# A change to a kernel

A Trainium2 kernel in raw Bass for eight cores. Each change is traced through the code before it is run; then its result is given, and at the end why.

## The inputs

From the reference program:

~~~python
D_MODEL = 1024
BATCH = 8
SEQ = 2048
DEPTH = 1
CHUNK = 128
A_GROUPS = 8
A_GROUP_DIM = D_MODEL // A_GROUPS
A_WIDTH = A_GROUPS * A_GROUP_DIM
B_HEADS = 16
B_HEAD_DIM = D_MODEL // B_HEADS
B_WIDTH = B_HEADS * B_HEAD_DIM
DILATED_PATTERNS = ((128, 1), (512, 4), (2048, 16))
N_BRANCHES = 2
D_FF = 4 * D_MODEL
EPS = 1e-6
IN_SPLITS = (A_WIDTH, 2 * A_WIDTH, 2 * A_WIDTH + B_WIDTH, 2 * A_WIDTH + 2 * B_WIDTH,
             2 * A_WIDTH + 3 * B_WIDTH, 2 * A_WIDTH + 3 * B_WIDTH + D_MODEL)
IN_COLS = 2 * A_WIDTH + 3 * B_WIDTH + N_BRANCHES * D_MODEL
kernel_name = "hybrid_gmlp_dilated_alibi_block"
def setup_inputs(seed: int = 0) -> dict:
    key = jax.random.key(seed)
    ks = jax.random.split(key, 20)
    f32 = jnp.float32
    def nrm(k, shape, scale):
        return jax.random.normal(k, shape, f32) * scale
    def gain(k, n):
        return 1.0 + nrm(k, (DEPTH, n), 0.02)
    return {
        "x": nrm(ks[0], (BATCH, SEQ, D_MODEL), 1.0),
        "norm_mix_pre": gain(ks[1], D_MODEL),
        "w_in": nrm(ks[2], (DEPTH, D_MODEL, IN_COLS), D_MODEL ** -0.5),
        "b_gate": nrm(ks[3], (DEPTH, N_BRANCHES, D_MODEL), 0.02),
        "ln_v_g": gain(ks[4], A_WIDTH),
        "ln_v_b": nrm(ks[5], (DEPTH, A_WIDTH), 0.02),
        "w_s": nrm(ks[6], (DEPTH, A_GROUPS, CHUNK, CHUNK), 0.5 * CHUNK ** -0.5),
        "b_s": 1.0 + nrm(ks[7], (DEPTH, A_GROUPS, CHUNK), 0.02),
        "w_a_proj": nrm(ks[8], (DEPTH, A_WIDTH, D_MODEL), A_WIDTH ** -0.5),
        "w_b_proj": nrm(ks[9], (DEPTH, B_WIDTH, D_MODEL), B_WIDTH ** -0.5),
        "w_out": nrm(ks[10], (DEPTH, D_MODEL, D_MODEL), D_MODEL ** -0.5),
        "norm_mix_post": gain(ks[11], D_MODEL),
        "norm_ffn_pre": gain(ks[12], D_MODEL),
        "w_ff1": nrm(ks[13], (DEPTH, D_MODEL, D_FF), D_MODEL ** -0.5),
        "w_ff2": nrm(ks[14], (DEPTH, D_FF, D_MODEL), D_FF ** -0.5),
        "norm_ffn_post": gain(ks[15], D_MODEL),
    }
~~~

## The kernel

This version passes the check below. Parts that the changes do not touch are left out, as marked.

~~~python
import math
from contextlib import ExitStack
import numpy as np
import ml_dtypes
import concourse.bass as bass
import concourse.mybir as mybir
from concourse.bass_utils import run_bass_kernel_spmd
F32 = mybir.dt.float32
BF16 = mybir.dt.bfloat16
AF = mybir.ActivationFunctionType
ALU = mybir.AluOpType
EPS = 1e-6
SEQ = 2048
DM = 1024
NCORES = 8
NHP = 8
class Key:
    __slots__ = ("name", "ivs", "rows", "lastw", "readers", "over")
    def __init__(self, name, ivs, rows):
        self.name, self.ivs, self.rows = name, ivs, rows
        self.lastw = None
        self.readers = []
        self.over = []
def _overlap(a, b):
    if a.rows[0] >= b.rows[1] or b.rows[0] >= a.rows[1]:
        return False
    i = j = 0
    while i < len(a.ivs) and j < len(b.ivs):
        if a.ivs[i][0] < b.ivs[j][1] and b.ivs[j][0] < a.ivs[i][1]:
            return True
        if a.ivs[i][1] <= b.ivs[j][1]:
            i += 1
        else:
            j += 1
    return False
def _covers(a, b):
    if a.rows[0] > b.rows[0] or a.rows[1] < b.rows[1]:
        return False
    i = 0
    for lo, hi in b.ivs:
        while i < len(a.ivs) and a.ivs[i][1] < hi:
            i += 1
        if i >= len(a.ivs) or a.ivs[i][0] > lo:
            return False
    return True
class Buf:
    def __init__(self, P, name, off, shape, dt):
        self.P, self.name, self.off = P, name, off
        self.shape = list(shape)
        self.es = 4 if dt == F32 else 2
        self.t = P.nc.alloc_sbuf_tensor_at("sb_" + name, [128] + self.shape, dt, offset=P.base + off)
        n = self.es
        for s in shape:
            n *= s
        self.size = n
        assert P.base + off + n <= P.nc.sbuf_usable_end, (name, off, n)
        self.cache = {}
    def __getitem__(self, idx):
        return self.t[idx]
    def key(self, *sel, rows=(0, 128)):
        sel = tuple(sel) + (None,) * (len(self.shape) - len(sel))
        c = (sel, rows)
        k = self.cache.get(c)
        if k is None:
            rng = []
            for s, n in zip(sel, self.shape):
                if s is None:
                    rng.append((0, n))
                elif isinstance(s, int):
                    rng.append((s, s + 1))
                else:
                    rng.append(s)
            strides = [1] * len(self.shape)
            for i in range(len(self.shape) - 2, -1, -1):
                strides[i] = strides[i + 1] * self.shape[i + 1]
            ivs = [(0, 1)]
            for (a, b), st, n in zip(rng, strides, self.shape):
                if (a, b) == (0, n):
                    ivs = [(lo * n, hi * n) for lo, hi in ivs]
                else:
                    ivs = [(x * n + a, x * n + b) for lo, hi in ivs for x in range(lo, hi)]
            merged = []
            for lo, hi in sorted(ivs):
                if merged and merged[-1][1] == lo:
                    merged[-1] = (merged[-1][0], hi)
                else:
                    merged.append((lo, hi))
            k = self.P.mkkey(f"{self.name}{sel}", [(self.off + lo * self.es, self.off + hi * self.es) for lo, hi in merged], rows)
            self.cache[c] = k
        return k
# ... lines 91 to 93 left out
class Plan:
    ENGS = ("pe", "act", "dve", "pool", "sp")
    def __init__(self, nc, es):
        self.nc, self.es = nc, es
        self.base = (nc.sbuf_base + 63) // 64 * 64
        self.ops = []
        self.keys = []
        self.named = {}
        self.chan_last = {}
        self.prio = 0.0
    def mkkey(self, name, ivs, rows=(0, 128)):
        k = Key(name, ivs, rows)
        for o in self.keys:
            if _overlap(k, o):
                k.over.append(o)
                o.over.append(k)
        self.keys.append(k)
        return k
    def nkey(self, name):
        k = self.named.get(name)
        if k is None:
            k = self.named[name] = Key(name, [], (0, 128))
        return k
    def bank(self, b):
        return self.nkey(("bank", b))
    def _add(self, eng, fns, cost, reads, writes, prio, nb=0, chan=None, lat=0.0, name=""):
# ... lines 120 to 122 left out
        o.prio = self.prio if prio is None else prio
        o.preds, o.order, o.succ = set(), set(), []
        isdma = nb > 0
        def need(p, raw):
            if p is None or p is o:
                return
            same = p.eng == eng and p.nb == 0 and not isdma
            if same and eng == "pe":
                o.order.add(p)
            else:
                o.preds.add(p)
# ... lines 134 to 159 left out
    def pe(self, mms, reads, banks, prio=None, name=""):
        cost = 0.0
        fns = []
        for (out, l, r, st, sp, n, slow) in mms:
            cost += max(n / 2400.0 + 0.0025, 0.050) * (0.85 if slow else 1.0)
            fns.append(lambda e, out=out, l=l, r=r, st=st, sp=sp:
                       e.matmul(out, lhsT=l, rhs=r, start=st, stop=sp, skip_group_check=True))
        return self._add("pe", fns, cost, reads, [self.bank(b) for b in banks], prio, lat=0.17, name=name)
    def tr(self, outs_ins, ident, reads, banks, prio=None, name=""):
        fns = [lambda e, a=a, b=b: e.transpose(out=a, in_=b, identity=ident) for a, b in outs_ins]
        return self._add("pe", fns, 0.06 * len(fns), reads, [self.bank(b) for b in banks], prio, lat=0.17, name=name)
    def act(self, fn, n, reads, writes, banks=(), prio=None, name="", acc=False):
        return self._add("act", [fn], (0.45 if acc else 0.23) + n / 1370.0, reads, list(writes) + [self.bank(b) for b in banks], prio, lat=0.02, name=name)
    def dve(self, fn, n, reads, writes, banks=(), prio=None, name="", rate=1):
        return self._add("dve", [fn], 0.1 + n / (870.0 * rate), reads, list(writes) + [self.bank(b) for b in banks], prio,
                         lat=0.04, name=name)
    def pool(self, fn, us, reads, writes, prio=None, name=""):
        return self._add("pool", [fn], us, reads, writes, prio, lat=0.05, name=name)
    def dma(self, q, fns, nbytes, chan, reads, writes, prio=None, name="", after=None, lat=2.0):
        if not isinstance(fns, (list, tuple)):
            fns = [fns]
        cost = (0.45 if q != "pool" else 0.7) * len(fns)
        o = self._add(q, list(fns), cost, reads, writes, prio, nb=nbytes, chan=chan, lat=lat, name=name)
        if after is not None:
            o.preds.add(after)
        return o
    def chain(self, ops):
        for a, b in zip(ops, ops[1:]):
            b.order.add(a)
# ... lines 189 to 252 left out
    def emit(self):
        nc = self.nc
        sems = {e: self.es.enter_context(nc.semaphore("s_" + e)) for e in self.ENGS}
        cnt = {e: 0 for e in self.ENGS}
        ccnt = {}
        for o in self.glob:
            if o.nb:
                c = o.chan
                if c not in sems:
                    sems[c] = self.es.enter_context(nc.semaphore("d_" + str(c)))
# ... lines 263 to 288 left out
        def replay(lst, e):
            for it in lst:
                if it[0] == "w":
                    e.wait_ge(it[1], it[2])
                else:
                    o = it[1]
                    for j, fn in enumerate(o.fns):
                        ins = fn(e)
                        if o.nb:
                            ins.then_inc(it[2], 16)
                        elif j == len(o.fns) - 1:
                            ins.then_inc(it[2], 1)
        with nc.Block() as block:
            @block.tensor
            def _(e):
                replay(lists["pe"], e)
            @block.scalar
            def _(e):
                replay(lists["act"], e)
            @block.vector
            def _(e):
                replay(lists["dve"], e)
            @block.gpsimd
            def _(e):
                replay(lists["pool"], e)
            @block.sync
            def _(e):
                replay(lists["sp"], e)
def build_nc():
    nc = bass.Bass("TRN2", target_bir_lowering=False)
    def din(name, shape, dt=F32):
        return nc.dram_tensor(name, list(shape), dt, kind="ExternalInput").ap()
# ... lines 321 to 336 left out
    out_d = nc.dram_tensor("out", [SEQ, DM], F32, kind="ExternalOutput").ap()
    vscr_d = nc.dram_tensor("v_scr", [4, 4, 128, 4, 384], BF16).ap()
    x1_d = nc.dram_tensor("x1_scr", [16, 128, DM], F32).ap()
    w1b_d = nc.dram_tensor("w1_bf", [16, 128, 2048], BF16).ap()
    w1c_d = nc.dram_tensor("w1_comb", [16, 128, 2048], BF16).ap()
    w2b_d = nc.dram_tensor("w2_bf", [4, 128, 8192], BF16).ap()
    w2c_d = nc.dram_tensor("w2_comb", [4, 128, 8192], BF16).ap()
    es = ExitStack()
    P = Plan(nc, es)
    psall = es.enter_context(nc.psum_tensor("pst", [128, 8, 512], F32))
    def ps(b):
        return psall[:, b, :]
    def psr(b, lo, hi):
        return psall[lo:hi, b, :]
    K = 1024
    def buf(name, off, shape, dt=BF16):
        return Buf(P, name, int(off), shape, dt)
    def toks(ap, i):
        c, a = i // 4, i % 4
        return ap.rearrange("(m r) d -> r m d", r=16)[c + 4 * a]
# ... lines 357 to 366 left out
    QT = [buf(f"QT{i}", (112 + 4 * i) * K, [2048]) for i in range(2)]
    KT = [buf(f"KT{i}", (120 + 4 * i) * K, [2048]) for i in range(2)]
# ... lines 369 to 373 left out
    EB = [buf(f"EB{i}", 160 * K + 2560 * i, [2, 640]) for i in range(2)]
# ... lines 375 to 379 left out
    NX, NXN = 8, 4
# ... lines 381 to 389 left out
    P.prio = -2000.0
# ... lines 391 to 398 left out
    def keep(n):
        return P.pe([(ps(2), warm[:, 0:128], warm[:], True, True, 512, False)] * n, [warm.key()], [2], prio=-3000.0)
    seq, gmm = [keep(6)], []
    for hf in range(2):
        gmm.append(P.pe([(ps(6 + hf), ones1[0:1, :], grow[0:1, 512 * hf:512 * hf + 512], True, True, 2048, False)], [ones1.key(), grow.key()],
                        [6 + hf]))
        P.dve(lambda e, hf=hf: e.tensor_copy(out=gbc[:, 512 * hf:512 * hf + 512], in_=ps(6 + hf)), 512, [],
              [gbc.key((512 * hf, 512 * hf + 512))], [6 + hf])
    def load_wqk(hp, prio, after=None):
        d = hp % 2 if hp < NHP - 1 else 2
        P.dma("pool", lambda e: e.dma_start(out=wqk[d][:].rearrange("p k c -> p (k c)"), in_=wqk_d[hp]), 1e6, f"wqk{d}", [],
              [wqk[d].key()], prio=prio, after=after)
    def load_eb(hp, prio, after=None):
        d = hp % 2
        P.dma("sp", lambda e: e.dma_start(out=EB[d][:].rearrange("p a c -> p (a c)"), in_=eb_d[hp]), 0.33e6, f"eb{d}", [], [EB[d].key()],
              prio=prio, after=after)
    def load_wv(pr, prio, after=None):
        d = pr % 2
        P.dma("pool", lambda e: e.dma_start(out=wvb[d][:].rearrange("p k c -> p (k c)"), in_=wv_d[pr]), 1e6, f"wvb{d}", [],
              [wvb[d].key()], prio=prio, after=after)
    nhalf = buf("nhalf", C0 + 1024, [4], F32)
    P.pool(lambda e: e.memset(nhalf[:], -0.5), 0.3, [], [nhalf.key()], prio=-3000)
    XORD = list(range(16))
# ... lines 422 to 431 left out
        P.pool(lambda e, i=i: e.tensor_scalar(out=stat[:, 16 + i:17 + i], in0=stat[:, i:i + 1], scalar1=1.0 / DM, scalar2=EPS, op0=ALU.mult,
                                              op1=ALU.add), 0.25, [ks], [kr], prio=pr)
        P.pool(lambda e, i=i: e.tensor_tensor(out=stat[:, 16 + i:17 + i], in0=stat[:, 16 + i:17 + i], in1=nhalf[:, 0:1], op=ALU.pow), 0.6,
               [kr, nhalf.key()], [kr], prio=pr)
        P.dve(lambda e, b=b, n=n, i=i: e.scalar_tensor_tensor(out=xn[n % NXN][:], in0=xt[b][:], scalar=stat[:, 16 + i:17 + i], in1=gbc[:],
                                                              op0=ALU.mult, op1=ALU.mult), 1024, [kx, kr, gbc.key()], [kn], prio=pr)
# ... lines 438 to 452 left out
        P.dve(lambda e, i=i: e.memset(stg[i][:, :, :, 64:128], 1.0), 2048, [], [stg[i].key()], prio=-1950 + i)
    T = 100.0
    pctr = [0]
    def pbank():
        pctr[0] += 1
        return 6 + pctr[0] % 2
    k0v = [[P.mkkey(f"KT0_{d}w{w}", [(KT0[d].off + 2 * (128 * b + 32 * w), KT0[d].off + 2 * (128 * b + 32 * w + 32)) for b in range(16)])
            for w in range(4)] for d in range(2)]
    def k0key(d, w):
        return k0v[d][w]
    first = []
    def proj_qk(hp, pos, only=range(8)):
# ... lines 465 to 489 left out
    def proj_v(pr, rng, pos):
        d = pr % 2
        for i2 in rng:
            P.prio = pos(i2)
            bk = pbank()
            mms = []
            for u in range(2):
                i = 2 * i2 + u
                for kc in range(8):
                    mms.append((ps(bk)[:, 256 * u:256 * u + 256], hT[:, kc, 128 * i:128 * i + 128], wvb[d][:, kc, :],
                                kc == 0 and u == 0, kc == 7, 256, False))
            first.append(P.pe(mms, [wvb[d].key(), hTt[2 * i2], hTt[2 * i2 + 1]], [bk]))
            o = stg[d][:, 2 * i2:2 * i2 + 2, :, :].rearrange("p t h (s c) -> p (t h) s c", s=3)[:, :, 0:3:2, :]
            P.dve(lambda e, bk=bk, o=o: e.tensor_copy(out=o, in_=ps(bk).rearrange("p (a s c) -> p a s c", a=4, s=2)), 512, [],
                  [stg[d].key((2 * i2, 2 * i2 + 2))], [bk])
            if i2 % 2 == 1:
                q = i2 // 2
                P.dma("sp", lambda e, q=q: e.dma_start(out=vscr_d[pr, q],
                                                       in_=stg[d][:, 4 * q:4 * q + 4, :, :].rearrange("p t h c -> p t (h c)")),
                      393e3, f"vs{d}_{q}", [stg[d].key((4 * q, 4 * q + 4))], [P.nkey(("vscr", pr, q))])
    def load_v(hp, prio):
        d, pr, hh = hp % 2, hp // 2, hp % 2
        src = vscr_d[pr].rearrange("c m a x -> (c m a) x")[:, 192 * hh:192 * hh + 192]
        rd = [P.nkey(("vscr", pr, q)) for q in range(4)]
        s0 = src.rearrange("(c b q) x -> c q b x", c=4, q=32)
        P.dma("sp", [lambda e, c=c: e.dma_start(out=V0[d][32 * c:32 * c + 32, :, :], in_=s0[c]) for c in range(4)], 786e3, f"v0_{d}", rd,
              [V0[d].key()], prio=prio)
        P.dma("sp", lambda e: e.dma_start(out=V1[d][:], in_=src.rearrange("(b p) x -> p b x", p=128)), 786e3, f"v1_{d}", rd, [V1[d].key()],
              prio=prio + 1)
    NCV = [3, 3, 2, 3, 3, 3, 3, 0]
    conv = []
    for g in range(16):
        conv.append(lambda g=g: P.dma("pool", lambda e: e.dma_start(out=w1b_d[g], in_=w1_d[g]), 1e6, f"cv{g % 2}", [],
                                      [P.nkey(("w1b", g))], after=anchor[0]))
    for h in range(4):
        for q in range(4):
            c = slice(2048 * h, 2048 * h + 2048)
            conv.append(lambda q=q, h=h, c=c: P.dma("pool", lambda e: e.dma_start(out=w2b_d[q][:, c], in_=w2_d[q][:, c]), 1e6, f"cv{q % 2}", [],
                                                    [P.nkey(("w2b", q, h))], after=anchor[0]))
    anchor = [None]
    pctr3 = [0]
    sctr, p0ctr, p12ctr, ectr, lctr = [0], [0], [0], [0], [0]
    def view(buf2, rows):
        return buf2[rows, :].rearrange("p (t m) -> p t m", m=128)
    def s_job(hp, p, blocks, prio):
        d = hp % 2
        P.prio = prio
# ... lines 537 to 539 left out
        for n, blk in enumerate(blocks):
            for hh in range(2):
                rows = slice(64 * hh, 64 * hh + 64)
                kv, qv = view(KT[d], rows), view(QT[d], rows)
                if p == 0:
# ... lines 545 to 547 left out
                    n0, nn = 256 * n, 16 * w
                elif p == 1:
                    c, m = blk
                    kk = KT1[d][rows, 512 * c + 128 * m:512 * c + 128 * m + 128]
# ... lines 552 to 559 left out
        W = n0 + nn
        if p == 2:
            ks = [KT[d].key((512 * (blocks[0] // 4), 512 * (blocks[0] // 4) + 512)), QT[d].key((512 * (blocks[0] // 4), 512 * (blocks[0] // 4) + 512))]
        elif p == 1:
            c = blocks[0][0]
            ks = [KT1[d].key((512 * c, 512 * c + 512)), QT[d].key((512 * c, 512 * c + 512))]
# ... lines 566 to 580 left out
        def mul(o, i0, i1, n):
            P.dve(lambda e: e.tensor_tensor(out=o, in0=i0, in1=i1, op=ALU.mult), n, rk, [pt.key()], rate=2, name="mask")
        if p == 2:
            f = lambda t: t[:, :, :].rearrange("p h (a q) -> p h a q", a=4)
# ... lines 585 to 595 left out
        return pt
    def pv_class(hp, c, p0t, p1t, p2t, prio):
        d, pr, hj = hp % 2, hp // 2, hp % 2
        sd = pr % 2
        bks = (4, 5)
        if hp >= 6:
            r = [(4, 5, 7)[(pctr3[0] + j) % 3] for j in range(2)]
            pctr3[0] += 2
            bks = tuple(r)
        if hp == NHP - 1 and c == 3:
            bks = (0, 1)
        P.prio = prio
        first = [True, True]
        def lhs(V, blk, hh):
            return V[:, blk, 64 * hh:64 * hh + 128]
        def out(hh, a0, an, m0, mn):
            o = ps(bks[hh]).rearrange("p (a m) -> p a m", a=4)
            return o[:, a0:a0 + an, m0:m0 + mn]
        for hs in (((0,), (1,)) if hp >= 6 else ((0, 1),)):
            bk = [bks[hh] for hh in hs]
            for j in range(8):
                mms = []
                for blk in (2 * j, 2 * j + 1):
                    w = 16 if blk < 15 else 8
                    for hh in hs:
                        r = p0t[j][:, hh, 256 * (blk % 2) + 4 * w * c:256 * (blk % 2) + 4 * w * c + 4 * w]
                        mms.append((out(hh, 0, 4, 8 * blk, w), lhs(V0[d], blk, hh), r.rearrange("p (a m) -> p a m", a=4), first[hh], False,
                                    4 * w, False))
                        first[hh] = False
                P.pe(mms, [V0[d].key(), p0t[j].key()], bk, name="pv0")
            for n2 in range(2):
                mms = []
                for m in (2 * n2, 2 * n2 + 1):
                    w = 64 if m < 3 else 32
                    for hh in hs:
                        r = p1t[n2][:, hh, 256 * (m % 2):256 * (m % 2) + 4 * w]
                        mms.append((out(hh, 0, 4, 32 * m, w), lhs(V1[d], 4 * c + m, hh), r.rearrange("p (a m) -> p a m", a=4), False, False,
                                    4 * w, False))
                P.pe(mms, [V1[d].key(), p1t[n2].key()], bk, name="pv1")
            mms = []
            for a in range(4):
                for hh in hs:
                    mms.append((ps(bks[hh])[:, 128 * a:128 * a + 128], stg[sd][:, 4 * c + a, hj, 64 * hh:64 * hh + 128],
                                p2t[:, hh, 128 * a:128 * a + 128], False, a == 3, 128, False))
            anchor[0] = P.pe(mms, [stg[sd].key((4 * c, 4 * c + 4)), p2t.key()], bk, name="pv2")
        P.prio = prio - 20
        lr = Lr[lctr[0] % 2]
        lctr[0] += 1
        for hh in range(2):
            lo = 64 * hh
            P.act(lambda e, hh=hh, lo=lo: e.activation(out=lr[lo:lo + 64, :], in_=psr(bks[hh], 64 - lo, 128 - lo), func=AF.Ln), 512, [],
                  [lr.key(rows=(lo, lo + 64))], [bks[hh]], name="ln")
        P.act(lambda e: e.activation(out=lr[:], in_=lr[:], func=AF.Exp, scale=-1.0), 512, [lr.key()], [lr.key()], name="rexp")
        for hh in range(2):
            lo = 64 * hh
            P.dve(lambda e, hh=hh, lo=lo: e.tensor_tensor(out=ybT[lo:lo + 64, hp, 512 * c:512 * c + 512], in0=psr(bks[hh], lo, lo + 64),
                                                          in1=lr[lo:lo + 64, :], op=ALU.mult), 512, [lr.key()],
                  [ybT.key(hp, (512 * c, 512 * c + 512), rows=(lo, lo + 64))], [bks[hh]], name="norm")
    seq += gmm
    for nm in ("w16 t0 w4 t1 w4 t2 w4 t3 w6 k0 t4 q0 t5 w4 t6 v0 t7 v1 k1 t8 q1 t9 t10 v2 t11 v3 k2 t12 q2 t13 t14 v4 t15 v5 "
               "k3 q3 v6 v7").split():
        n = int(nm[1:])
        if nm[0] == "w":
            seq.append(keep(n))
        elif nm[0] == "t":
            seq.append(trs[n])
        elif nm[0] == "v":
            proj_v(0, [n], lambda i: -1980.0 + 20 * i)
            seq.append(first[-1])
        else:
            proj_qk(0, lambda i, n: -1990.0 + 20 * i, [2 * n + (nm[0] == "q")])
            seq.append(first[-1])
    P.chain(seq)
    load_v(0, -1500.0)
    load_eb(0, -1600.0, gate[9])
    for hp in range(NHP):
        b0 = hp * T
        if hp < NHP - 1:
            load_eb(hp + 1, b0 - 10, anchor[0] or gate[15])
            if hp < NHP - 3:
                load_wqk(hp + 2, b0 + 60)
            elif hp == NHP - 3:
                load_wqk(hp + 2, b0 - 5, anchor[0])
            pv_ = hp // 2 + 1
            if pv_ < 4:
                if hp % 2 == 1 or hp == 0:
                    load_wv(pv_ if hp == 0 else pv_ + 1, b0 + 20, gate[15]) if (hp == 0 or pv_ + 1 < 4) else None
                proj_v(pv_, range(4) if hp % 2 == 0 else range(4, 8), lambda i, b0=b0: b0 - 15 + 15 * (i % 4))
        p0t = [s_job(hp, 0, [2 * j, 2 * j + 1], b0 + j * 5 - 15) for j in range(8)]
        for c in range(4):
            p1t = [s_job(hp, 1, [(c, 2 * n2), (c, 2 * n2 + 1)], b0 + (8 + 3 * c + n2) * 5 - 15) for n2 in range(2)]
            p2t = s_job(hp, 2, [4 * c + a for a in range(4)], b0 + (10 + 3 * c) * 5 - 15)
            pv_class(hp, c, p0t, p1t, p2t, b0 + (11 + 3 * c) * 5)
            if c >= 4 - NCV[hp]:
                P.prio = b0 + (11 + 3 * c) * 5 + 1
                conv.pop(0)()
            if c == 0 and hp < NHP - 1:
                proj_qk(hp + 1, lambda i, n, b0=b0, hp=hp: b0 + (12 if hp < 6 else 7) * i)
                load_v(hp + 1, b0 + (15 if hp % 2 == 0 else 40))
    gc = buf("gc", 64 * K, [16, 1024])
    yaT = buf("yaT", 96 * K, [8, 2048])
    wva = buf("wva", 144 * K, [8, 1024])
    wu = [buf(f"wu{i}", o * K, [8, 128]) for i, o in enumerate((132, 134, 140, 142, 128, 130, 136, 138))]
    Rx = buf("Rx", 160 * K, [8, 512], F32)
    wsTf = buf("wsTf", 176 * K, [1024], F32)
    BS = buf("BS", 180 * K, [1024], F32)
    wsT = buf("wsT", 184 * K, [8, 128])
    maskt = buf("maskt", 186 * K, [128], F32)
    onesf = buf("onesf", 186.5 * K, [128], F32)
    bst = [buf(f"bst{i}", 187 * K + 64 * i, [16], F32) for i in range(4)]
    epsc = buf("epsc", 187.5 * K, [16], F32)
    gv = [buf(f"gv{i}", (188 + 4 * i) * K, [1024], F32) for i in range(2)]
    hTc = [buf(f"hTc{i}", o * K, [8, 128]) for i, o in enumerate((64, 66, 68, 70, 92, 104, 160, 198, 200, 202))]
    tmpm = [buf(f"tmpm{i}", (196 + i) * K, [512]) for i in range(2)]
    M0 = 800.0
    P.prio = M0 - 100
    for q in range(4):
        P.dma("pool", lambda e, q=q: e.dma_start(out=wva[:, 2 * q:2 * q + 2, :].rearrange("p k c -> p (k c)"), in_=wva_d[q]), 1e6, f"wva{q}",
              [], [wva.key((2 * q, 2 * q + 2))], prio=M0 - 180 + q)
    P.dma("sp", lambda e: e.dma_start(out=wsTf[:], in_=wsT_d[:, :]), 0.5e6, "c3", [], [wsTf.key()])
    P.dma("sp", lambda e: e.dma_start(out=maskt[:], in_=mask_d[:, :]), 64e3, "c4", [], [maskt.key()])
    P.dma("sp", lambda e: e.dma_start(out=BS[:], in_=bs_d[0:1, :].partition_broadcast(128)), 0.5e6, "c5", [], [BS.key()])
    P.prio = M0 - 10
    P.dve(lambda e: e.tensor_scalar(out=small[:, bg_c:bg_c + 16], in0=small[:, bg_c:bg_c + 16], scalar1=0.5, scalar2=1.0, op0=ALU.mult,
                                    op1=ALU.mult), 16, [ksm], [ksm])
    P.pool(lambda e: e.memset(epsc[:], -0.5), 0.3, [], [epsc.key()])
    P.pool(lambda e: e.memset(onesf[:], 1.0), 0.3, [], [onesf.key()])
    NRAW = 7
    raw = [buf(f"raw{i}", o * K, [1024], F32) for i, o in enumerate((112, 120, 128, 136, 88, 100, 72))]
    lastexp = [o for o in P.ops if o.name == "rexp"][-1]
    def vbanks(n):
        if n < NRAW:
            return (6, 6)
        return {NRAW: (2, 3)}.get(n, (6, 7))
    def gslot(n):
        return (n + 6) % 16
    for n in range(16):
        P.prio = M0 + 4 * n
        hc = hTc[n if n < 7 else 7 + (n - 7) % 3]
        P.pool(lambda e, n=n, hc=hc: e.tensor_copy(out=hc[:].rearrange("p k (t m) -> p k t m", t=16),
                                                   in_=hT[:].rearrange("p k (t m) -> p k t m", t=16)[:, :, :, 8 * n:8 * n + 8]), 1.3,
               [hT.key()], [hc.key()], prio=M0 + 4 * n - (150 if n < 7 else 10))
        bb = vbanks(n)
        g_, b_ = gv[n % 2], bst[n % 4]
        for hf in range(2):
            P.pe([(ps(bb[hf]), hc[:, kc, :], wva[:, kc, 512 * hf:512 * hf + 512], kc == 0, kc == 7, 512, False) for kc in range(8)],
                 [hc.key(), wva.key()], [bb[hf]], name="va")
            if n < NRAW:
                r_ = raw[n]
                rk = r_.key((512 * hf, 512 * hf + 512))
                P.dve(lambda e, hf=hf, bb=bb, r_=r_: e.tensor_copy(out=r_[:, 512 * hf:512 * hf + 512], in_=ps(bb[hf])), 512, [], [rk], [bb[hf]])
                gl = P.act(lambda e, hf=hf, r_=r_, g_=g_: e.activation(out=g_[:, 512 * hf:512 * hf + 512], in_=r_[:, 512 * hf:512 * hf + 512],
                                                                      func=AF.Gelu_apprx_tanh), 512, [rk],
                           [g_.key((512 * hf, 512 * hf + 512))], name="gelu")
            else:
                gl = P.act(lambda e, hf=hf, bb=bb, g_=g_: e.activation(out=g_[:, 512 * hf:512 * hf + 512], in_=ps(bb[hf]),
                                                                      func=AF.Gelu_apprx_tanh), 512, [],
                           [g_.key((512 * hf, 512 * hf + 512))], [bb[hf]], name="gelu")
            gl.preds.add(lastexp)
            if n < NRAW:
                gl.prio = M0 + 40 + n
            P.dve(lambda e, hf=hf, g_=g_, b_=b_: e.bn_stats(out=b_[:, 6 * hf:6 * hf + 6], in_=g_[:, 512 * hf:512 * hf + 512]), 512,
                  [g_.key((512 * hf, 512 * hf + 512))], [b_.key((6 * hf, 6 * hf + 6))])
        P.dve(lambda e, b_=b_: e.bn_aggr(out=b_[:, 12:14], in_=b_[:, 0:12]), 12, [b_.key((0, 12))], [b_.key((12, 14))])
        P.pool(lambda e, b_=b_: e.tensor_scalar(out=b_[:, 14:15], in0=b_[:, 13:14], scalar1=1.0, scalar2=EPS, op0=ALU.mult, op1=ALU.add),
               0.3, [b_.key((12, 14))], [b_.key((14, 15))])
        P.pool(lambda e, b_=b_: e.tensor_tensor(out=b_[:, 15:16], in0=b_[:, 14:15], in1=epsc[:, 0:1], op=ALU.pow), 0.8,
               [b_.key((14, 15)), epsc.key()], [b_.key((15, 16))])
        P.dve(lambda e, b_=b_: e.scalar_tensor_tensor(out=b_[:, 14:15], in0=b_[:, 12:13], scalar=-1.0, in1=b_[:, 15:16], op0=ALU.mult,
                                                      op1=ALU.mult), 1, [b_.key((12, 16))], [b_.key((14, 15))])
        P.act(lambda e, n=n, g_=g_, b_=b_: e.activation(out=gc[:, gslot(n), :], in_=g_[:], func=AF.Identity, scale=b_[:, 15:16],
                                                        bias=b_[:, 14:15]), 1024, [g_.key(), b_.key((14, 16))], [gc.key(gslot(n))])
    P.prio = M0 + 20
    P.dve(lambda e: e.tensor_tensor(out=wsTf[:].rearrange("p (g t) -> p g t", g=8), in0=wsTf[:].rearrange("p (g t) -> p g t", g=8),
                                    in1=maskt[:].unsqueeze(1).broadcast_to([128, 8, 128]), op=ALU.mult), 1024, [wsTf.key(), maskt.key()],
          [wsTf.key()])
    P.dve(lambda e: e.tensor_copy(out=wsT[:].rearrange("p g t -> p (g t)"), in_=wsTf[:]), 1024, [wsTf.key()], [wsT.key()])
    for hf in range(2):
        P.pe([(ps(4 + hf), onesf[:], wsTf[:, 512 * hf:512 * hf + 512], True, True, 2048, False)], [onesf.key(), wsTf.key()], [4 + hf])
        for gi in range(4):
            g = 4 * hf + gi
            P.dve(lambda e, g=g, gi=gi, hf=hf: e.scalar_tensor_tensor(
                out=BS[:, 128 * g:128 * g + 128], in0=ps(4 + hf)[:, 128 * gi:128 * gi + 128], scalar=small[:, lb_c + g:lb_c + g + 1],
                in1=BS[:, 128 * g:128 * g + 128], op0=ALU.mult, op1=ALU.add), 128, [ksm, BS.key()], [BS.key((128 * g, 128 * g + 128))], [4 + hf],
                prio=M0 + 2)
    for g in range(8):
        o = Rx[:, g, :].rearrange("p (t b m) -> p t b m", t=16, b=4)
        P.dve(lambda e, g=g, o=o: e.tensor_copy(
            out=o, in_=BS[:, 128 * g:128 * g + 128].rearrange("p (t m) -> p t m", t=16).unsqueeze(2).broadcast_to([128, 16, 4, 8])), 512,
            [BS.key((128 * g, 128 * g + 128))], [Rx.key(g)], prio=M0 + 70 + g)
# ... lines 786 to 791 left out
    for g in range(8):
        for w in range(4):
# ... lines 794 to 798 left out
            P.act(lambda e, bk=bk, g=g, w=w: e.activation(out=yaT[:, g, 512 * w:512 * w + 512], in_=ps(bk), func=AF.Gelu_apprx_tanh), 512, [],
                  [yaT.key(g, (512 * w, 512 * w + 512))], [bk])
        anchor[0] = P.ops[-1]
        P.prio = U0 + 10 * g + 4
        conv.pop(0)()
        for n4 in range(4):
# ... lines 805 to 811 left out
            P.dve(lambda e, bk=bk, g=g, tm=tm: e.scalar_tensor_tensor(out=tm[:], in0=ps(bk), scalar=small[:, lg_c + g:lg_c + g + 1],
                                                                      in1=Rx[:, g, :], op0=ALU.mult, op1=ALU.add), 512,
                  [ksm, Rx.key(g)], [tm.key()], [bk])
            y = yv[:, g, :, 32 * n4:32 * n4 + 32]
            P.dve(lambda e, y=y, tm=tm: e.tensor_tensor(out=y, in0=y, in1=tm[:].rearrange("p (t q) -> p t q", t=16), op=ALU.mult), 512,
                  [tm.key(), yaT.key(g)], [yaT.key(g)], rate=2)
    merged = buf("merged", 64 * K, [8, 2048])
# ... lines 819 to 822 left out
    PB = [buf(f"PB{i}", (160 + 8 * i) * K, [8, 512]) for i in range(4)]
# ... lines 824 to 846 left out
    for cb in range(8):
# ... lines 848 to 854 left out
        for w in range(4):
# ... lines 856 to 860 left out
            for j in (0, 1, 3, 2):
# ... lines 862 to 867 left out
                P.pe([(pj, wb[:, j, kc, :], srcs[j][:, kc, 512 * w:512 * w + 512], kc == 0, kc == 7, 512, False) for kc in range(8)],
                     [wb.key(), sk[j]], [bkj[j]], name="g" + str(j))
                s_, m = sg[it % 2], mA[it % 2 if cb < 7 else 0]
                if j < 2:
                    P.act(lambda e, j=j, cb=cb, pj=pj, s_=s_: e.activation(out=s_[j][:], in_=pj, func=AF.Tanh, scale=0.5,
                                                                           bias=small[:, bg_c + 8 * j + cb:bg_c + 8 * j + cb + 1]), 512, [ksm],
                          [s_[j].key()], [bkj[j]], name="tanh")
                elif j == 3:
                    P.dve(lambda e, pj=pj, s_=s_: e.scalar_tensor_tensor(out=s_[1][:], in0=s_[1][:], scalar=1.0, in1=pj, op0=ALU.add,
                                                                         op1=ALU.mult), 512, [s_[1].key()], [s_[1].key()], [bkj[j]])
                else:
                    P.dve(lambda e, pj=pj, s_=s_, m=m: e.scalar_tensor_tensor(out=m[:], in0=s_[0][:], scalar=1.0, in1=pj, op0=ALU.add,
                                                                              op1=ALU.mult), 512, [s_[0].key()], [m.key()], [bkj[j]])
                    anchor[0] = P.ops[-1]
            P.dve(lambda e, cb=cb, w=w, s_=s_, m=m: e.tensor_tensor(out=merged[:, cb, 512 * w:512 * w + 512], in0=m[:], in1=s_[1][:],
                                                                    op=ALU.add), 512, [m.key(), s_[1].key()],
                  [merged.key(cb, (512 * w, 512 * w + 512))])
            prep(it, G0 + 20 * cb + 5 * w - (6 if it else 0), anchor[0])
        if conv:
            P.prio = G0 + 20 * cb + 12
# ... lines 888 to 890 left out
    xn3 = [buf(f"xn3_{i}", o * K, [1024]) for i, o in enumerate((202, 44))]
    gpost = buf("gpost", 184 * K, [1024], F32)
    gpre = buf("gpre", 188 * K, [1024], F32)
    junk3 = buf("junk3", 204 * K, [512])
    NEARLY = 4
# ... lines 896 to 898 left out
    F0 = 1200.0
    P.dma("sp", lambda e: e.dma_start(out=gpost[:], in_=gains_d[1:2, :].partition_broadcast(128)), 512e3, "gpo", [], [gpost.key()],
          prio=F0 - 5)
    P.dma("sp", lambda e: e.dma_start(out=gpre[:], in_=gains_d[2:3, :].partition_broadcast(128)), 512e3, "gpr", [], [gpre.key()],
          prio=F0 - 4)
    h2T = merged
    fgate = {}
    for i in range(16):
        P.prio = F0 + 4 * i if i >= NEARLY else G0 + 140 + 5 * (i + 1) - 2
        early = i < NEARLY
        s_, x_ = st[i % 4], xo[xslot[i]]
        junk5, junk6 = junks[0 if early else 1]
        bb = (0, 1) if i == 6 else ((4, 5), (6, 7))[(i + (i > 6)) % 2]
        kx = x_.key()
        P.dma("sp", lambda e, i=i, x_=x_: e.dma_start(out=x_[:], in_=toks(x_d, i)), 512e3, f"xo{xslot[i]}", [], [kx], prio=P.prio - 8 if not early else G0 + 120 + i)
        km = [merged.key(None, (128 * i, 128 * i + 128))]
        for hf in range(2):
            P.pe([(ps(bb[hf]), merged[:, kc, 128 * i:128 * i + 128], wout[:, kc, 512 * hf:512 * hf + 512], kc == 0, kc == 7, 512, False)
                  for kc in range(8)], km + [wout.key()], [bb[hf]], name="oproj")
            fgate[i] = P.ops[-1]
        pp = psall[:, bb[0]:bb[0] + 2, :].rearrange("p b c -> p (b c)")
        n_, t_ = xn3[0 if early else i % 2], tp[i % 2]
        rstd = lambda src, dst, eps, s_=s_: (
            P.pool(lambda e: e.tensor_scalar(out=s_[:, dst:dst + 1], in0=s_[:, src:src + 1], scalar1=1.0 / DM, scalar2=eps, op0=ALU.mult,
                                             op1=ALU.add), 0.25, [s_.key((src, src + 1))], [s_.key((dst, dst + 1))]),
            P.pool(lambda e: e.tensor_tensor(out=s_[:, dst:dst + 1], in0=s_[:, dst:dst + 1], in1=nhalf[:, 0:1], op=ALU.pow), 0.6,
                   [s_.key((dst, dst + 1)), nhalf.key()], [s_.key((dst, dst + 1))]))
        P.act(lambda e, pp=pp, s_=s_, junk5=junk5: e.activation(out=junk5[:], in_=pp, func=AF.Square, accum_out=s_[:, 0:1]), 1024, [],
              [junk5.key(), s_.key((0, 1))], bb, acc=True)
        rstd(0, 4, 4 * EPS)
        if early:
            P.dve(lambda e, pp=pp, s_=s_: e.scalar_tensor_tensor(out=pp, in0=pp, scalar=s_[:, 4:5], in1=gpost[:], op0=ALU.mult,
                                                                 op1=ALU.mult), 1024, [s_.key((4, 5)), gpost.key()], [], bb)
            P.dve(lambda e, x_=x_, pp=pp: e.tensor_tensor(out=x_[:], in0=pp, in1=x_[:], op=ALU.add), 1024, [kx], [kx], bb)
        else:
            P.dve(lambda e, pp=pp, s_=s_, t_=t_: e.scalar_tensor_tensor(out=t_[:], in0=pp, scalar=s_[:, 4:5], in1=gpost[:], op0=ALU.mult,
                                                                        op1=ALU.mult), 1024, [s_.key((4, 5)), gpost.key()], [t_.key()], bb)
            P.dve(lambda e, x_=x_, t_=t_: e.tensor_tensor(out=x_[:], in0=t_[:], in1=x_[:], op=ALU.add), 1024, [kx, t_.key()], [kx])
        P.dma("sp", lambda e, i=i, x_=x_: e.dma_start(out=x1_d[i], in_=x_[:]), 512e3, f"x1s{xslot[i]}", [kx], [P.nkey(("x1", i))])
        P.act(lambda e, x_=x_, s_=s_, junk6=junk6: e.activation(out=junk6[:], in_=x_[:], func=AF.Square, accum_out=s_[:, 5:6]), 1024, [kx],
              [junk6.key(), s_.key((5, 6))], acc=True)
        rstd(5, 7, EPS)
        P.dve(lambda e, x_=x_, s_=s_, n_=n_: e.scalar_tensor_tensor(out=n_[:], in0=x_[:], scalar=s_[:, 7:8], in1=gpre[:], op0=ALU.mult,
                                                                    op1=ALU.mult), 1024, [kx, s_.key((7, 8)), gpre.key()], [n_.key()])
        bk = 3 if i <= NEARLY else 2 + i % 2
        pbf = ps(bk).bitcast(BF16)
        P.tr([(pbf[:, 128 * kc:128 * kc + 128], n_[:, 128 * kc:128 * kc + 128]) for kc in range(8)], ident[:], [n_.key(), kid], [bk])
        kh = h2T.key(None, (128 * i, 128 * i + 128))
        P.act(lambda e, i=i, pbf=pbf: e.activation(out=h2T[:, :, 128 * i:128 * i + 128], in_=pbf.rearrange("p (k t) -> p k t", k=8),
                                                   func=AF.Copy), 1024, [], [kh], [bk])
    hid = buf("hid", 0, [16, 2, 1024])
    TB = buf("TB", 96 * K, [3, 4, 512])
    S1 = buf("S1", 108 * K, [16, 512])
    gfin = buf("gfin", 124 * K, [1024], F32)
    NRING = 5
    RO = [152, 160, 168, 192, 184]
    r1 = [buf(f"r1_{i}", o * K, [7, 4, 128]) for i, o in enumerate(RO)]
    r2 = [buf(f"r2_{i}", o * K, [8, 512]) for i, o in enumerate(RO)]
    SNO = [144, 146, 148, 150, 128, 130, 132, 134, 136, 138, 140, 142]
    sn = [buf(f"sn{i}", o * K, [512], F32) for i, o in enumerate(SNO)]
    sne = [buf(f"sne{i}", (108 + 2 * i) * K, [512], F32) for i in range(8)]
    NMIX = 6
    xb = [buf(f"xi{i}", (176 + 4 * i) * K, [2, 512], F32) for i in range(2)]
    hx = buf("hx", 64 * K, [8, 2, 512], F32)
    xis = [(f"xh{s}_{j}", (lambda a, s=s, j=j: hx[:, 2 * j + a, s, :]), hx[:, 2 * j:2 * j + 2, s, :], hx.key((2 * j, 2 * j + 2), s),
            [hx.key(2 * j + a, s) for a in range(2)]) for s in range(2) for j in range(4)]
    xis += [(f"xb{j}", (lambda a, j=j: xb[j][:, a, :]), xb[j][:], xb[j].key(), [xb[j].key(a) for a in range(2)]) for j in range(2)]
# ... lines 966 to 968 left out
    P.dma("sp", lambda e: e.dma_start(out=gfin[:], in_=gains_d[3:4, :].partition_broadcast(128)), 512e3, "gfi", [], [gfin.key()], prio=L0 - 10)
    P.dve(lambda e: e.tensor_scalar(out=gfin[:], in0=gfin[:], scalar1=math.sqrt(DM), scalar2=0.0, op0=ALU.mult, op1=ALU.add), 1024, [gfin.key()],
          [gfin.key()], prio=L0 - 4, rate=2)
    ring = [0]
    bset = [0]
    def rslot():
        i = ring[0] % NRING if ring[0] >= NMIX else ring[0] % 4
        ring[0] += 1
        return i
    for s in range(2):
        LS = L0 + 300 * s
        t0 = 1024 * s
        n1, n2 = slice(t0, t0 + 512), slice(t0 + 512, t0 + 1024)
        k1, k2 = (t0, t0 + 512), (t0 + 512, t0 + 1024)
        lo, hi = (0, 4), (4, 8)
        def tt(o, i0, i1, op, rk, wk, prio, n=2048):
            P.dve(lambda e: e.tensor_tensor(out=o, in0=i0, in1=i1, op=op), n, rk, [wk], prio=prio, rate=2, name="comb")
        p = LS - 5 if s else F0 + 4 * 7 + 1.5
        tt(TB[:, 0], h2T[:, 0:4, n2], h2T[:, 0:4, n1], ALU.subtract, [h2T.key(lo, k1), h2T.key(lo, k2)], TB.key(0), p)
        tt(TB[:, 1], h2T[:, 4:8, n2], TB[:, 0], ALU.subtract, [h2T.key(hi, k2), TB.key(0)], TB.key(1), p)
        tt(h2T[:, 0:4, n2], h2T[:, 4:8, n2], h2T[:, 0:4, n2], ALU.subtract, [h2T.key(hi, k2), h2T.key(lo, k2)], h2T.key(lo, k2), p)
        tt(TB[:, 2], h2T[:, 4:8, n1], TB[:, 1], ALU.subtract, [h2T.key(hi, k1), TB.key(1)], TB.key(2), p)
        rhs = {"B11": (lambda kc: h2T[:, kc, n1], h2T.key(lo, k1)), "B21": (lambda kc: h2T[:, 4 + kc, n1], h2T.key(hi, k1)),
               "B22": (lambda kc: h2T[:, 4 + kc, n2], h2T.key(hi, k2)), "T1": (lambda kc: TB[:, 0, kc, :], TB.key(0)),
               "T2": (lambda kc: TB[:, 1, kc, :], TB.key(1)), "T3": (lambda kc: h2T[:, kc, n2], h2T.key(lo, k2)),
               "T4": (lambda kc: TB[:, 2, kc, :], TB.key(2))}
        for g in range(16):
# ... lines 996 to 1008 left out
            def mmp(j, m, r, bk, st, wt=wt, g0=g0, gd=gd):
                f, kr = rhs[r]
                P.prio = g0 + gd * j
                P.pe([(ps(bk), wt[:, m, kc, :], f(kc), st and kc == 0, kc == 3, 512, False) for kc in range(4)], [wt.key(m), kr], [bk], name="ff1")
                P.prio -= 2.0
            def snap(o, bk):
                P.act(lambda e: e.activation(out=o[:], in_=ps(bk), func=AF.Copy), 512, [], [o.key()], [bk], name="snap")
            def evict(h, nn, a, bk):
                P.dve(lambda e, g=g: e.tensor_tensor(out=hid[:, g, h, 512 * nn:512 * nn + 512], in0=ps(bk), in1=a[:], op=ALU.add), 512, [a.key()],
                      [hid.key(g, h, (512 * nn, 512 * nn + 512))], [bk])
            def relu(h, c0, c1):
                P.dve(lambda e, g=g: e.tensor_scalar(out=hid[:, g, h, c0:c1], in0=hid[:, g, h, c0:c1], scalar1=0.0, scalar2=0.0, op0=ALU.max,
                                                     op1=ALU.max), c1 - c0, [hid.key(g, h, (c0, c1))], [hid.key(g, h, (c0, c1))], rate=4)
            def square(h, c0, c1):
                P.dve(lambda e, g=g: e.tensor_tensor(out=hid[:, g, h, c0:c1], in0=hid[:, g, h, c0:c1], in1=hid[:, g, h, c0:c1], op=ALU.mult),
                      c1 - c0, [hid.key(g, h, (c0, c1))], [hid.key(g, h, (c0, c1))], rate=2)
            mmp(0, 0, "B11", ba, True)
# ... lines 1026 to 1053 left out
        A = {"A11": lambda g, c: hid[:, g, 0, c], "A12": lambda g, c: hid[:, g, 1, c], "A22": lambda g, c: hid[:, g, 1, 512 + c.start:512 + c.stop],
             "S3": lambda g, c: hid[:, g, 0, 512 + c.start:512 + c.stop], "S": lambda g, c: S1[:, g, c]}
        def akey(nm, gk, p):
            c, d = (128 * p, 128 * p + 128), (512 + 128 * p, 640 + 128 * p)
            return {"A11": lambda: hid.key(gk, 0, c), "A12": lambda: hid.key(gk, 1, c), "A22": lambda: hid.key(gk, 1, d),
                    "S3": lambda: hid.key(gk, 0, d), "S": lambda: S1.key(gk, c)}[nm]()
        s1, u2, u3 = sn[0:4], sn[4:8], sn[8:12]
        st_ = {}
        for o, (nm, src, q, bank0, start) in enumerate((("A11", "b", 1, 0, True), ("A12", "b", 2, 4, True), ("S", "c", 0, 4, True),
# ... lines 1063 to 1065 left out
            for h in range(2):
                rs = rslot()
                wt = r2[rs]
                sl.append(wt)
                hc = slice(4096 * h, 4096 * h + 4096)
                srcd = w2b_d if src == "b" else w2c_d
                rk = [P.nkey(("w2b", q, 2 * h + i)) for i in range(2)] if src == "b" else [P.nkey(("w2c", 8 * h + i)) for i in range(8)]
                P.dma("sp", lambda e, wt=wt, srcd=srcd, q=q, hc=hc: e.dma_start(out=wt[:].rearrange("p g c -> p (g c)"), in_=srcd[q][:, hc]), 1.05e6,
                      f"rg{rs}a", rk, [wt.key()], prio=F2 + 16 * o + 8 * h - 60)
            order = [(h, p) for h in range(2) for p in range(4)] if o < 5 + (s == 0) else [(h, p) for p in range(4) for h in range(2)]
            for h, p in order:
# ... lines 1077 to 1092 left out
                def snp(d, bk=bk):
                    P.act(lambda e: e.activation(out=d[:], in_=ps(bk), func=AF.Copy), 512, [], [d.key()], [bk], name="snap")
                def acc(d, bk):
                    P.dve(lambda e: e.tensor_tensor(out=d[:], in0=ps(bk), in1=d[:], op=ALU.add), 512, [d.key()], [d.key()], [bk])
                def sq(src, col, rk, bks, sp_=sp_):
                    P.act(lambda e: e.activation(out=junk4[:], in_=src, func=AF.Square, accum_out=sp_[:, col:col + 1]), 512, rk,
                          [junk4.key(), sp_.key((col, col + 1))], bks, acc=True)
                def fin(i, halves, c0, sp_=sp_):
# ... lines 1101 to 1109 left out
                    for hf, (src, k, bks) in enumerate(halves):
                        hs = slice(512 * hf, 512 * hf + 512)
                        P.dve(lambda e, src=src, hf=hf, xh=xh: e.scalar_tensor_tensor(out=xh(hf), in0=src, scalar=sp_[:, c0 + 3:c0 + 4], in1=xh(hf),
                                                                                      op0=ALU.mult, op1=ALU.add), 512, [rk, kh[hf]] + k, [kh[hf]], bks)
                        if s:
                            P.dma(oq, lambda e, i=i, xh=xh, hf=hf, hs=hs: e.dma_start(out=toks(out_d, i)[:, hs], in_=xh(hf)), 256e3, xc + f"s{hf}",
# ... lines 1116 to 1119 left out
                def gain(src, hf, k, bks=()):
                    P.dve(lambda e: e.tensor_tensor(out=src, in0=src, in1=gfin[:, 512 * hf:512 * hf + 512], op=ALU.mult), 512, k + [gfin.key()], k, bks)
                if o == 0:
                    snp(s1[p])
# ... lines 1124 to 1148 left out
_CACHE = {}
def _tokens():
    t, m = np.meshgrid(np.arange(16), np.arange(128), indexing="ij")
    return 16 * m + (t // 4) + 4 * (t % 4)
# ... lines 1153 to 1180 left out
def kernel(x, norm_mix_pre, w_in, b_gate, ln_v_g, ln_v_b, w_s, b_s, w_a_proj, w_b_proj, w_out,
# ... lines 1182 to 1187 left out
    U, VA, Q, KK, VB, GA, GB = [win[:, 1024 * j:1024 * j + 1024] for j in range(7)]
    def pk(w):
        return w.reshape(8, 128, w.shape[1]).transpose(1, 0, 2)
# ... lines 1191 to 1222 left out
~~~

## The check

Each version is built for the chip and then run in the instruction-level simulator with its race detector on. The run must end, and the outputs must be finite and agree with the reference within bounds. A version can fail by a data race, a semaphore race, a deadlock, NaN or inf, wrong values, a read of memory that it has not written, or a refusal by the build. The simulator fills memory that was never written with NaN and refuses most reads of bytes that still belong to an earlier tile. The race detector takes semaphore waits and drains, with what follows from them, as order. Queue order serves between TensorE's matmuls and transposes, except in the row-tile case below; on another engine it does not order a compute instruction's write after an earlier compute instruction's read, whatever the distance. It also counts as data races, when nothing orders them, two engines on one PSUM bank and 32-partition quadrant, reads included; two matmuls from different row tiles of one tiling mode into one bank and quadrant; and two Pool instructions in which different Q7 cores both read or both write the same 16 partitions, the cores being counted from each operand's start partition. A wait on an engine's compute instruction covers its earlier compute instructions. Most reads of SBUF or PSUM bytes last written under another tensor's name are refused, padding included.

## Change 1, to the kernel above

~~~diff
--- before.py
+++ after.py
@@ -674,8 +674,8 @@
             load_eb(hp + 1, b0 - 10, anchor[0] or gate[15])
             if hp < NHP - 3:
                 load_wqk(hp + 2, b0 + 60)
-            elif hp == NHP - 3:
-                load_wqk(hp + 2, b0 - 5, anchor[0])
+            elif hp == NHP - 4:
+                load_wqk(hp + 3, b0 - 5, anchor[0])
             pv_ = hp // 2 + 1
             if pv_ < 4:
                 if hp % 2 == 1 or hp == 0:
@@ -683,8 +683,8 @@
                 proj_v(pv_, range(4) if hp % 2 == 0 else range(4, 8), lambda i, b0=b0: b0 - 15 + 15 * (i % 4))
         p0t = [s_job(hp, 0, [2 * j, 2 * j + 1], b0 + j * 5 - 15) for j in range(8)]
         for c in range(4):
-            p1t = [s_job(hp, 1, [(c, 2 * n2), (c, 2 * n2 + 1)], b0 + (8 + 3 * c + n2) * 5 - 15) for n2 in range(2)]
-            p2t = s_job(hp, 2, [4 * c + a for a in range(4)], b0 + (10 + 3 * c) * 5 - 15)
+            p1t = [s_job(hp, 1, [(c, 2 * n2), (c, 2 * n2 + 1)], b0 + (8 + 3 * c + n2) * 5 - (15 if hp < 6 else 25)) for n2 in range(2)]
+            p2t = s_job(hp, 2, [4 * c + a for a in range(4)], b0 + (10 + 3 * c) * 5 - (15 if hp < 6 else 25))
             pv_class(hp, c, p0t, p1t, p2t, b0 + (11 + 3 * c) * 5)
             if c >= 4 - NCV[hp]:
                 P.prio = b0 + (11 + 3 * c) * 5 + 1
@@ -720,7 +720,7 @@
                                     op1=ALU.mult), 16, [ksm], [ksm])
     P.pool(lambda e: e.memset(epsc[:], -0.5), 0.3, [], [epsc.key()])
     P.pool(lambda e: e.memset(onesf[:], 1.0), 0.3, [], [onesf.key()])
-    NRAW = 7
+    NRAW = 6
     raw = [buf(f"raw{i}", o * K, [1024], F32) for i, o in enumerate((112, 120, 128, 136, 88, 100, 72))]
     lastexp = [o for o in P.ops if o.name == "rexp"][-1]
     def vbanks(n):
@@ -731,7 +731,7 @@
         return (n + 6) % 16
     for n in range(16):
         P.prio = M0 + 4 * n
-        hc = hTc[n if n < 7 else 7 + (n - 7) % 3]
+        hc = hTc[n if n < 6 else 6 + (n - 6) % 4]
         P.pool(lambda e, n=n, hc=hc: e.tensor_copy(out=hc[:].rearrange("p k (t m) -> p k t m", t=16),
                                                    in_=hT[:].rearrange("p k (t m) -> p k t m", t=16)[:, :, :, 8 * n:8 * n + 8]), 1.3,
                [hT.key()], [hc.key()], prio=M0 + 4 * n - (150 if n < 7 else 10))
@@ -932,7 +932,7 @@
             P.dve(lambda e, x_=x_, pp=pp: e.tensor_tensor(out=x_[:], in0=pp, in1=x_[:], op=ALU.add), 1024, [kx], [kx], bb)
         else:
             P.dve(lambda e, pp=pp, s_=s_, t_=t_: e.scalar_tensor_tensor(out=t_[:], in0=pp, scalar=s_[:, 4:5], in1=gpost[:], op0=ALU.mult,
-                                                                        op1=ALU.mult), 1024, [s_.key((4, 5)), gpost.key()], [t_.key()], bb)
+                                                                        op1=ALU.mult), 1024, [s_.key((4, 5)), gpost.key()], [t_.key()], bb, prio=P.prio - 5)
             P.dve(lambda e, x_=x_, t_=t_: e.tensor_tensor(out=x_[:], in0=t_[:], in1=x_[:], op=ALU.add), 1024, [kx, t_.key()], [kx])
         P.dma("sp", lambda e, i=i, x_=x_: e.dma_start(out=x1_d[i], in_=x_[:]), 512e3, f"x1s{xslot[i]}", [kx], [P.nkey(("x1", i))])
         P.act(lambda e, x_=x_, s_=s_, junk6=junk6: e.activation(out=junk6[:], in_=x_[:], func=AF.Square, accum_out=s_[:, 5:6]), 1024, [kx],
~~~

### Trace

1. The hunks, in the diff's order.
 - (a) The last `elif` in the head loop: the test goes from `hp == NHP - 3` to `hp == NHP - 4`, and the call from `load_wqk(hp + 2, ...)` to `load_wqk(hp + 3, ...)`. It touches `wqk[2]`, channel `wqk2` and the pool DMA queue.
 - (b) The priorities of the `s_job` calls for p=1 and p=2: 10 lower for hp 6 and 7.
 - (c) `NRAW` 7 to 6: `raw[6]` drops out, and `vbanks` for n=6 changes.
 - (d) The `hTc` slot rotation: `n if n < 6 else 6 + (n - 6) % 4`.
 - (e) `prio=P.prio - 5` on the post-norm scale on the Vector engine for i >= 4.

2. Hunk (a), run by hand with NHP = 8. The chain after the change reads `if hp < NHP - 3:`, that is hp < 5, `load_wqk(hp + 2, b0 + 60)`; then `elif hp == NHP - 4:`, that is hp == 4.
 - hp=0: the first branch loads head pair 2 into `wqk[0]`.
 - hp=1: pair 3 into `wqk[1]`.
 - hp=2: pair 4. hp=3: pair 5.
 - hp=4: 4 < 5 holds, so the first branch loads pair 6 into `wqk[0]`. The `elif` is not evaluated.
 - hp=5: 5 < 5 is false and 5 == 4 is false. Nothing is loaded.
 - hp=6: both tests are false. Nothing is loaded.
 - hp=7: excluded by `if hp < NHP - 1`.
 So the new `elif` can never be taken. Before the change, hp=5 met `hp == NHP - 3` and called `load_wqk(7, ...)`.

3. Which bytes lose their writer? In `load_wqk`, `d = hp % 2 if hp < NHP - 1 else 2`. For argument 7 this gives d=2; for arguments 0 to 6 it gives 0 or 1. Only the argument 7 writes `wqk[2]`, and that call is gone. The initial loads stand in left-out lines. They can reasonably be only pairs 0 and 1, since the loop supplies 2 onward and the earlier code supplied 7 explicitly at hp=5.

4. Is `wqk[2]` still read? At hp=6, c=0, the line `if c == 0 and hp < NHP - 1:` holds (6 < 7), and `proj_qk(hp + 1, ...)` runs as `proj_qk(7, ...)`. Its body is partly left out, so its index expression is not visible. Two cases cover it.
 - It uses the same rule as `load_wqk` and reads `wqk[2]`. The version before the change loaded pair 7's weights only there, and passed, so this is the case that agrees with a correct result.
 - It reads `wqk[1]`, which holds pair 5's weights after hp=3. Then the earlier version would have computed pair 7 from pair 5's weights and could not have passed.
 The first case stands: the projection matmuls for pair 7 take their weights from `wqk[2]`.

5. What is in those bytes at that time? `wqk[2]` has its own `Buf` and its own `alloc_sbuf_tensor_at` tensor. No printed line other than `load_wqk` with d=2 writes under that name. If its offset shares space with an earlier buffer and these bytes were written through it, the bytes were last written under another tensor's name and the read is refused. If no buffer was written there, they were never written. Both are a read of memory without its own data. The dependency tracker would not help: a key without a writer simply yields no predecessor, as far as the visible `need(p, raw)` shows with `if p is None or p is o: return`. Whether the left-out part of `_add` asserts on it is not visible.

6. Hunk (b): does a lower priority number let a score job overtake a needed slot? For hp=6, p=1, c=0, n2=0 the priority is b0 + 40 - 25 = b0 + 15, level with p=0, j=6 (30 - 15 = 15), so some p=1 work may be scheduled ahead of the last p=0 job. Tracking works through `reads`, `writes` and bank keys recorded in program order, for instance `P.pe(mms, [V0[d].key(), p0t[j].key()], bk, name="pv0")`, where the P·V matmuls read the tiles by key. Priorities only choose among work whose predecessors are scheduled. The ring of score tiles is in left-out lines, but their slot choice follows call order, which this hunk leaves alone. No printed line turns this into a missing wait.

7. Hunk (c): n=6 now takes the `else` arm. `vbanks(6)` gives `{6: (2, 3)}.get(6)` = (2, 3), and `vbanks(7)` gives (6, 7). The matmuls name `[bb[hf]]`, and the Gelu reads `ps(bb[hf])` while naming `[bb[hf]]` in its banks, so bank and reader are the same: 2 then 3. Does this hold bank 2 or 3 against score work of pair 7? The Gelu has `gl.preds.add(lastexp)`, and `lastexp` is the last `rexp` already in `P.ops`; its own producers come earlier in program order. No edge leads from pair 7's work back to the n=6 matmuls, because the bank keys add edges only from earlier to later calls. No cycle arises. `raw[6]` at 72 K is allocated and never read, and n=5 still uses `raw[5]` at 100 K.

8. Hunk (d): the slots are n=0..5 → 0..5, n=6 → 6, 7 → 7, 8 → 8, 9 → 9, 10 → 6, 14 → 6, 15 → 7. All indices stay within the ten entries. `hTc[6]` lies at 160 K and shares bytes with `EB0` and with `Rx` at 160 K, whose row g=0 takes 160–162 K. Could n=14 overwrite `Rx[0]`? The writes of `Rx` come after the n loop in program order, and `Rx.key(g)` overlaps the `hTc[6]` key, so the Vector write must wait for the n=14 matmuls. Each read of `hc` follows a Pool write under that same name in the same trip. This closes on `[hT.key()], [hc.key()]` and `[hc.key(), wva.key()]`.

9. Hunk (e): `prio=P.prio - 5` passes to `dve(..., prio=...)`, a legal keyword of that method. The op still names `[s_.key((4, 5)), gpost.key()]`, `[t_.key()]` and `bb`, so it cannot precede the rstd ops or the out-projection. Only the order among ready ops moves.

10. Weighing. Hunks (b) to (e) change order or slots under tracked keys, and no fault follows from them. Hunk (a) makes its own branch unreachable and removes the only load of `wqk[2]`, on every schedule. The projection of pair 7 reads it during the head loop, before any output is written, so the refused read should stop the run there before NaN or wrong values could be compared. The remaining doubt lies in unseen lines: an initial load of pair 7, or a builder assertion. The forecast is a read of memory that was never written, or that still holds another tensor's data.

Verdict before the run: it reads memory that it has not written, or goes out of bounds (chance of passing: 4 in 100).

### Result

The version read memory that it had not written, or went out of bounds.

~~~text
RuntimeError: Attempt to read data for sbuf tensor sb_wqk2_64 (id: 27) accessed memory that's uninitialized
~~~

## Trying a fix

Steps 2 to 4 of the trace already found this fault. The message names `sb_wqk2_64`, the tensor of `wqk[2]`: `elif hp == NHP - 4:` sits behind `hp < NHP - 3`, so `load_wqk(7, ...)` never runs. A repair can make that load reachable at hp=4 beside pair 6's.

~~~diff
--- before.py
+++ after.py
@@ -675,5 +675,5 @@
             if hp < NHP - 3:
                 load_wqk(hp + 2, b0 + 60)
-            elif hp == NHP - 4:
+            if hp == NHP - 4:
                 load_wqk(hp + 3, b0 - 5, anchor[0])
             pv_ = hp // 2 + 1
~~~

At hp=4 both loads now run: pair 6 into `wqk[0]`, pair 7 into `wqk[2]` on its own channel, before `proj_qk(7, ...)` at hp=6. The load stands one head earlier, so a buffer that shares its bytes and is read during hp=4 would be overwritten; the offset is left out, but `wvb[1]` was still read after the old load, and `wvb[0]` is finished after hp=3. The other hunks keep tracked keys, so a pass is likely. Chance of passing: 88 in 100.

The patched version passed the check.

The run confirms that the reachable load of pair 7 ends the refused read, and that the earlier place at hp=4 raised no fault in the simulator; the patched version was not run on a chip. The patch cures the fault and gives up no part of the change. The place at hp=4 is the one the change aims at, not the only one that could supply the buffer: the version before the change loaded it at hp=5 and passed. That hunks (b) to (e) are harmless alone was not tested. The offset of `wqk[2]` stays unseen.

## Why change 1 failed

The rule comes from the check's text: a version can fail by a read of memory that it has not written. Before the change the `elif` tested `NHP - 3`, that is 5, a value that `if hp < NHP - 3:` leaves free, so hp = 5 loaded pair 7 into its own buffer in time for hp = 6. A chip would be harmed too (not run): by the code, pair 7's Q and K would be formed from whatever bytes lay there.

The trace in hindsight. Steps 2 and 3 decided it and hold. Step 3 guessed that the left-out initial loads do not cover pair 7, and step 4 inferred from the earlier passing version that `proj_qk` reads that pair's own buffer. The failing run settles the first and agrees with the second, though its message does not name the reader. Step 5 left two cases open, never written or owned by another tensor: the message says uninitialized. The doubt in step 10 about a builder assertion is settled as well, since the kernel was built and ran to the read. Steps 6 to 9 found no fault in the other hunks, with step 6 leaning on left-out slot lines; the patched version keeps those hunks and passed, which agrees with them together but tests none alone.

To carry over. When a loop-index test in an `elif` is moved, run the whole chain for each trip to see that the earlier branch does not already take the new value, and confirm that each buffer selected by that call alone still has a writer before its read.
